# A change to a kernel

A Trainium2 kernel in raw Bass. Each change is traced through the code before it is run; then its result is given, and at the end why.

## The inputs

From the reference program:

~~~python
D_MODEL = 1024
BATCH = 1
SEQ = 512
DEPTH = 1
DEC_BATCH = 1
DEC_SEQ = 256
PAST_LEN = 128
D_MIX = D_MODEL
ATTN_WIDTH = D_MIX // 2
POOL_WIDTH = D_MIX - ATTN_WIDTH
V_HEAD_DIM = 128
MLA_HEADS = ATTN_WIDTH // V_HEAD_DIM
QK_NOPE_DIM = 128
QK_ROPE_DIM = 64
QK_DIM = QK_NOPE_DIM + QK_ROPE_DIM
Q_LORA_RANK = 384
KV_LORA_RANK = 256
ROPE_THETA = 10000.0
Q_BLOCK = 128
POOL_WINDOWS = (2, 4, 8, 16)
N_POOL_GROUPS = len(POOL_WINDOWS)
POOL_CH = POOL_WIDTH // N_POOL_GROUPS
IN_WIDTH = Q_LORA_RANK + KV_LORA_RANK + QK_ROPE_DIM + POOL_WIDTH
N_GROUPS = 4
EXPERTS_PER_GROUP = 8
N_EXPERTS = N_GROUPS * EXPERTS_PER_GROUP
TOP_K = 2
EXPERT_HIDDEN = 256
EPS = 1e-6
kernel_name = "hymba_mla_pool_hmoe_encoder"
_drawn_inputs = setup_inputs
def setup_inputs(seed: int = 0) -> dict:
    key = jax.random.key(seed)
    ks = jax.random.split(key, 22)
    f32 = jnp.float32
    def nrm(k, shape, fan_in):
        return jax.random.normal(k, shape, f32) * (fan_in ** -0.5)
    def gain(k, shape):
        return 1.0 + 0.1 * jax.random.normal(k, shape, f32)
    return {
        "x_prompt": jax.random.normal(ks[0], (BATCH, SEQ, D_MODEL), f32),
        "x_sample": jax.random.normal(ks[1], (DEC_BATCH, DEC_SEQ, D_MODEL), f32),
        "g_attn_norm": gain(ks[2], (DEPTH, D_MODEL)),
        "w_in": nrm(ks[3], (DEPTH, D_MODEL, IN_WIDTH), D_MODEL),
        "g_q_lat": gain(ks[4], (DEPTH, Q_LORA_RANK)),
        "g_kv_lat": gain(ks[5], (DEPTH, KV_LORA_RANK)),
        "w_uq": nrm(ks[6], (DEPTH, Q_LORA_RANK, MLA_HEADS * QK_DIM), Q_LORA_RANK),
        "w_ukv": nrm(ks[7], (DEPTH, KV_LORA_RANK, MLA_HEADS * (QK_NOPE_DIM + V_HEAD_DIM)), KV_LORA_RANK),
        "g_q_head": gain(ks[8], (DEPTH, QK_DIM)),
        "g_k_head": gain(ks[9], (DEPTH, QK_DIM)),
        "w_pool": nrm(ks[10], (DEPTH, N_POOL_GROUPS, POOL_CH, POOL_CH), POOL_CH),
        "pool_scale": gain(ks[11], (DEPTH, POOL_WIDTH)),
        "w_out": nrm(ks[12], (DEPTH, D_MIX, D_MODEL), D_MIX),
        "g_ffn_norm": gain(ks[13], (DEPTH, D_MODEL)),
        "w_group_router": nrm(ks[14], (DEPTH, D_MODEL, N_GROUPS), D_MODEL),
        "b_group_router": 0.01 * jax.random.normal(ks[15], (DEPTH, N_GROUPS), f32),
        "w_expert_router": nrm(ks[16], (DEPTH, D_MODEL, N_EXPERTS), D_MODEL),
        "b_expert_router": 0.01 * jax.random.normal(ks[17], (DEPTH, N_EXPERTS), f32),
        "w_gate": nrm(ks[18], (DEPTH, N_EXPERTS, D_MODEL, EXPERT_HIDDEN), D_MODEL),
        "w_up": nrm(ks[19], (DEPTH, N_EXPERTS, D_MODEL, EXPERT_HIDDEN), D_MODEL),
        "w_down": nrm(ks[20], (DEPTH, N_EXPERTS, EXPERT_HIDDEN, D_MODEL), EXPERT_HIDDEN),
    }
def setup_inputs(seed=0):
    import zlib
    import numpy as np
    out = dict(_drawn_inputs(seed))
    spreads = {}
    factors = {'g_q_lat': 3.152,
     'g_q_head': 3.731,
     'g_k_head': 3.481,
     'b_group_router': 46.914,
     'b_expert_router': 4.928}
    for name, (base, spread) in spreads.items():
        noise = np.random.default_rng([zlib.crc32(name.encode()), seed]).standard_normal(out[name].shape)
        drawn = base * np.exp(spread * noise) if base else spread * noise
        out[name] = __import__('jax').numpy.asarray(drawn.astype(out[name].dtype))
    for name, factor in factors.items():
        out[name] = (out[name] * factor).astype(out[name].dtype)
    return out
~~~

## The kernel

This version passes the check below. Parts that the changes do not touch are left out, as marked.

~~~python
from contextlib import ExitStack
import numpy as np
import concourse.bass as bass
from concourse import mybir
from concourse.alu_op_type import AluOpType as ALU
F32 = mybir.dt.float32
BF16 = mybir.dt.bfloat16
I32 = mybir.dt.int32
U32 = mybir.dt.uint32
ACT = mybir.ActivationFunctionType
AX = mybir.AxisListType
P = 128
D = 1024
KD = D // P
SEQS = (512, 256)
T = sum(SEQS)
NT = T // P
FIRST = (0, SEQS[0] // P)
TILES = tuple(s // P for s in SEQS)
H = 4
DN, DR, DV = 128, 64, 128
DQK = DN + DR
RQ, RKV = 384, 256
KQ, KKV = RQ // P, RKV // P
NU = 512
NG, GC = 4, 128
IN_W = RQ + RKV + DR + NU
WINDOWS = (2, 4, 8, 16)
HALO = max(WINDOWS) // 2
BANDW = P + 2 * HALO
EG, EPG = 4, 8
E = EG * EPG
FH = 256
LANE = 64
PAIRS = E // 2
PASSES = T // LANE
BLOCK = 2 * LANE * PAIRS
ROW = D + E
EPS = 1e-6
SCALE = float(DQK) ** -0.5
BIG = 1e30
C_ID, C_LTRI, C_COS, C_SIN = 0, P, 2 * P, 2 * P + 4 * DR
C_IOTA = C_SIN + 4 * DR
C_EBASE = C_IOTA + E
C_W = C_EBASE + E
def host_constants():
# ... lines 47 to 60 left out
    s = 3 * P
    for g, w in enumerate(WINDOWS):
        full = np.zeros((s, s), np.float64)
        for t in range(s):
# ... lines 65 to 72 left out
    tokens = (np.arange(P)[:, None] + P * np.arange(NT)[None, :]).astype(np.int32)
    slots = np.broadcast_to((T + np.arange(2 * LANE))[None, :, None], (PASSES, 2 * LANE, PAIRS))
    slots = np.ascontiguousarray(slots.reshape(-1, 1).astype(np.int32))
    zeros = np.zeros((P, ROW), np.float32)
    return {"consts": c, "band": band.reshape(P, -1), "tokens": tokens, "slots": slots, "zeros": zeros}
def build(nc, a, out):
    table = nc.dram_tensor("token_rows", [T + P, ROW], F32, kind="Internal").ap()
    slot_table = nc.dram_tensor("slot_tokens", [PASSES * BLOCK, 1], I32, kind="Internal").ap()
    ctx = ExitStack()
    with ctx:
        def sem(name):
            return ctx.enter_context(nc.semaphore(name))
        def region(size, *groups):
            got = []
            for group in groups:
                with ExitStack() as one:
                    used = 0
                    for name, shape, dt in group:
                        got.append(one.enter_context(nc.sbuf_tensor(name, shape, dt)))
                        used += (int(np.prod(shape[1:])) * (2 if dt == BF16 else 4) + 31) // 32 * 32
                    assert used <= size, (group[0][0], used, size)
            hold = group[0][0] + "_region"
            ctx.enter_context(nc.sbuf_tensor(hold, [P, size // 4], F32))
            return got
        (consts, bf_consts, g_attn, g_lat, g_nope, g_pool, r_bias, tok_ids, neg_half, idx_pos, counts_i,
         m_sum, w_router) = region(
            6 * 1024,
            [("consts_sb", [P, C_W], F32), ("bf_consts", [P, 2, P], BF16), ("g_attn", [P, KD], F32),
             ("g_lat", [P, KQ + KKV], F32), ("g_nope", [P, 2], F32), ("g_pool", [P, NG], F32),
             ("r_bias", [EG + E, 1], F32), ("tok_ids", [P, NT], I32), ("neg_half", [P, 8], F32),
             ("idx_pos", [P, NT, 2], I32), ("counts_i", [1, 4, PAIRS], I32), ("m_sum", [P, 2, E], BF16),
             ("w_router", [P, KD, EG + E], F32)])
        W_BYTES = 2 * (2 * KD * FH + 2 * D) * 4
        (w0,) = region(W_BYTES, [("expert_w0", [P, 2, 3, 2 * D], F32)])
        (qT, kT, w_in, _, w_out, w2, xT, s_act, hid, hT) = region(
            2 * H * T * 4 + KD * IN_W * 4,
            [("qT", [P, H, T], F32), ("kT", [P, H, T], F32), ("w_in_sb", [P, KD, IN_W], F32)],
            [("under_w_out", [P, 2 * H * T], F32), ("w_out_sb", [P, KD, D], F32)],
            [("expert_w2", [P, 2, 3, 2 * D], F32), ("xT", [P, 2, KD, P], F32), ("s_act", [P, 2, FH], F32),
             ("hid", [P, 2, 2, P], F32), ("hT", [P, 2, 2, P], F32)])
        (rT, v_sb, u_sb, x_res, h_sb, rows, a2T, g_ffn, route_f, route_u, h_junk,
         g_rows, more_rows, y_sb, idx_all, idx_now, gate) = region(
            3 * H * T * 4,
            [("rT", [P, 4, T], F32), ("v_sb", [P, NT, H * DV], F32), ("u_sb", [P, NT, NU], F32)],
            [("x_res", [P, D], F32), ("h_sb", [P, 2, D], F32), ("rows", [P, 2, ROW], F32),
             ("a2T", [P, KD, P], F32), ("g_ffn", [P, D], F32), ("route_f", [P, 420], F32),
             ("route_u", [P, 24], U32), ("h_junk", [P, D], F32)],
            [("g_rows", [P, 3, ROW], F32), ("more_rows", [P, ROW], F32), ("y_sb", [P, 4, D], F32),
             ("idx_all", [P, PAIRS + 1], I32), ("idx_now", [P, 7], I32), ("gate", [P, 4], F32)])
        (w_uq, w_ukv, x_sb, xn, aT, cn, cT, junk, q_n, q_x, q_r, k_n, k_raw, k_r, rope_t, rope_k, rope_tab, stats,
         p_sb, pT, dT, band, w_pool, a_stat, w1) = region(
            56064,
            [("w_uq_sb", [P, KQ, H * DQK], F32), ("w_ukv_sb", [P, KKV, H * (DN + DV)], F32),
             ("x_sb", [P, 2, D], F32), ("xn", [P, KD, P], F32), ("aT", [P, KD, P], F32),
             ("cn", [P, KQ + KKV, P], F32), ("cT", [P, KQ + KKV, P], F32), ("junk", [P, H * DQK], F32),
             ("q_n", [P, H, DN], F32), ("q_x", [P, H, DR], F32), ("q_r", [P, H, DR], F32),
             ("k_n", [P, H, DN], F32), ("k_raw", [P, DR], F32), ("k_r", [P, H, DR], F32),
             ("rope_t", [P, 2, H, DR], F32), ("rope_k", [P, DR], F32), ("rope_tab", [P, 4, 4, DR], F32),
             ("stats", [P, 48], F32)],
            [("p_sb", [P, 4, 512], F32), ("pT", [P, 2, 4, 512], F32), ("dT", [P, 2, T], F32),
             ("band_sb", [P, NG, 3, BANDW], F32), ("w_pool_sb", [P, NG, GC], F32), ("a_stat", [P, 4, 4], F32)],
            [("expert_w1", [P, 2, 3, 2 * D], F32)])
        weights = (w0, w1, w2)
        g_rope = q_x
        ps = ctx.enter_context(nc.psum_tensor("ps", [P, 8, 512], F32))
        ident = consts[:, C_ID:C_ID + P]
        iota = consts[:, C_IOTA:C_IOTA + E]
        ebase = consts[:, C_EBASE:C_EBASE + E]
        ones_bf, ltri_bf = bf_consts[:, 0, :], bf_consts[:, 1, :]
        consts_in, gains_in, setup_dram = sem("consts_in"), sem("gains_in"), sem("setup_dram")
        x_in = (sem("x_in0"), sem("x_in1"))
        w_in_in = [sem(f"w_in_in{n}") for n in range(3)]
        w_up_in, w_out_in, pool_in = sem("w_up_in"), sem("w_out_in"), sem("pool_in")
        x_res_in, g_ffn_in = sem("x_res_in"), sem("g_ffn_in")
        gu_in = [sem(f"gate_up_in{b}") for b in range(3)]
        dn_in = [sem(f"down_in{b}") for b in range(3)]
        neg_half_set, tables_set, bf_set = sem("neg_half_set"), sem("tables_set"), sem("bf_set")
        x_sq, x_ms, x_rstd, xn_done = sem("x_sq"), sem("x_ms"), sem("x_rstd"), sem("xn_done")
        x_tr, aT_done = sem("x_tr"), sem("aT_done")
        p1_done, p2_done, p3_done = sem("p1_done"), sem("p2_done"), sem("p3_done")
        c_sq, c_ms, c_rstd, cn_done, k_raw_done = sem("c_sq"), sem("c_ms"), sem("c_rstd"), sem("cn_done"), sem("k_raw_done")
        c_tr, cT_done, u_done = sem("c_tr"), sem("cT_done"), sem("u_done")
        q_mm, kv_mm, q_sq, q_ss, q_ms, q_rstd = (sem(n) for n in ("q_mm", "kv_mm", "q_sq", "q_ss", "q_ms", "q_rstd"))
        k_sq, k_ss, k_ms, k_eps, k_rstd, v_done = (sem(n) for n in ("k_sq", "k_ss", "k_ms", "k_eps", "k_rstd", "v_done"))
        qn_done, qx_done, kn_done, rope_step, qr_done, kr_done = (
            sem(n) for n in ("qn_done", "qx_done", "kn_done", "rope_step", "qr_done", "kr_done"))
        qn_tr, kn_tr, r_tr, qT_done, kT_done, rT_done = (
            sem(n) for n in ("qn_tr", "kn_tr", "r_tr", "qT_done", "kT_done", "rT_done"))
        s_ready, row_max, neg_max, exp_done, recip_done, p_done, p_tr = (
            sem(n) for n in ("s_ready", "row_max", "neg_max", "exp_done", "recip_done", "p_done", "p_tr"))
        pT_act, pT_dve = sem("pT_act"), sem("pT_dve")
        pv_done, o_act, o_dve = sem("pv_done"), sem("o_act"), sem("o_dve")
        d_mm, dT_done, mix_mm, mix_done = sem("d_mm"), sem("dT_done"), sem("mix_mm"), sem("mix_done")
        o_mm, h_done, h_sq, h_ms, h_rstd, a2_done = (sem(n) for n in ("o_mm", "h_done", "h_sq", "h_ms", "h_rstd", "a2_done"))
# ... lines 167 to 172 left out
        class PassSignals:
            def __init__(self, prefix, o):
                self.o = o
                self.gathered = [sem(f"{prefix}gathered{b}") for b in range(3 if o == 0 else 1)]
                self.x_tr, self.x_act, self.x_dve = sem(prefix + "x_tr"), sem(prefix + "x_act"), sem(prefix + "x_dve")
                self.gu_mm, self.silu_done = sem(prefix + "gu_mm"), sem(prefix + "silu_done")
                self.gate_done, self.hid_done = sem(prefix + "gate_done"), sem(prefix + "hid_done")
                self.h_tr, self.hT_done, self.y_mm = sem(prefix + "h_tr"), sem(prefix + "hT_done"), sem(prefix + "y_mm")
                self.y_act, self.y_dve, self.added = sem(prefix + "y_act"), sem(prefix + "y_dve"), sem(prefix + "added")
        main, over = PassSignals("main_", 0), PassSignals("more_", 1)
        pair_done = sem("pair_done")
        dma_go = sem("dma_go")
        over_idx_in = sem("more_idx_in")
        def w_gu(b, lane, k):
            return weights[b][:, lane, 0:2, k * FH:(k + 1) * FH]
        def w_dn(b, lane, k, n):
            return weights[b][:, lane, 2, k * D + n * 512:k * D + (n + 1) * 512]
        units = [(s, hp, qt) for s in range(2) for hp in range(2) for qt in range(TILES[s])]
        last_of_head = [m for m, (s, hp, qt) in enumerate(units) if qt == TILES[s] - 1]
        def x_dram(i):
            s = 0 if i < FIRST[1] else 1
            r = (i - FIRST[s]) * P
            return a["x_prompt" if s == 0 else "x_sample"][0, r:r + P, :]
        def load_pair(sp, j, b):
            for lane in range(2):
                e = PAIRS * lane + j
                for n, name in enumerate(("w_gate", "w_up")):
                    src = a[name][0, bass.ds(e, 1)].rearrange("e (p k) f -> p (e k f)", k=KD)
                    sp.dma_start(weights[b][:, lane, n, :], src).then_inc(gu_in[b], 16)
            for lane in range(2):
                e = PAIRS * lane + j
                src = a["w_down"][0, bass.ds(e, 1)].rearrange("e (p k) d -> p (e k d)", k=2)
                sp.dma_start(weights[b][:, lane, 2, :], src).then_inc(dn_in[b], 16)
        def pe_y_free(pe, j):
            if isinstance(j, int) and j == 0:
                return
            pe.wait_ge(main.y_act, j)
            pe.wait_ge(main.y_dve, j)
        def run_pairs(eng, pair):
            for b in range(3):
                pair(b, 0, b, False)
            with eng.Fori(1, PAIRS // 3) as i:
                for b in range(3):
                    pair(3 * i + b, i, b, False)
            pair(PAIRS - 1, PAIRS // 3, 0, True)
        def passes_counter(eng):
            before = eng.alloc_register("more_before")
            eng.reg_mov(before, 0)
            def run(j, again):
                todo = eng.value_load(counts_i[0:1, 3, bass.ds(j, 1)], min_val=0, max_val=PASSES - 1)
                with eng.If(todo > 0):
                    with eng.Fori(1, todo + 1) as p:
                        n = eng.snap(before)
                        again(n, p)
                        eng.reg_add(before, before, 1)
            return run
        def y_free(eng, q, n):
            if q is over:
                if not (isinstance(n, int) and n == 0):
                    eng.wait_ge(over.added, 16 * n)
            elif not (isinstance(n, int) and n < 3):
                eng.wait_ge(main.added, 16 * (n - 2))
        def pT_copy(eng, m, u):
            s, hp, qt = units[m]
            eng.wait_ge(p_tr, 2 * m + u + 1)
            g = sum(1 for x in last_of_head if x < m)
            if g >= 1:
                eng.wait_ge(pv_done, 2 * g)
            dst = pT[:, u, 0:TILES[s], qt * P:(qt + 1) * P]
            src = ps[:, 4 + u, 0:SEQS[s]].rearrange("p (c t) -> p c t", c=TILES[s])
            if u == 0:
                eng.activation(dst, src, ACT.Copy).then_inc(pT_act, 1)
            else:
                eng.tensor_copy(dst, src).then_inc(pT_dve, 1)
        def o_copy(eng, m, u):
            s, hp, qt = units[m]
            eng.wait_ge(pv_done, 2 * last_of_head.index(m) + u + 1)
            dst = qT[:, 2 * hp + u, FIRST[s] * P:FIRST[s] * P + SEQS[s]]
            if u == 0:
                eng.activation(dst, ps[:, 6, 0:SEQS[s]], ACT.Copy).then_inc(o_act, 1)
            else:
                eng.tensor_copy(dst, ps[:, 7, 0:SEQS[s]]).then_inc(o_dve, 1)
        N_GAINS = 17
        block = ctx.enter_context(nc.Block())
        @block.sync
        def _(sp):
            sp.dma_start(x_sb[:, 0, :], x_dram(0)).then_inc(x_in[0], 16)
            sp.dma_start(consts[:, :], a["consts"]).then_inc(consts_in, 16)
            w_in_d = a["w_in"][0].rearrange("(p k) n -> p k n", k=KD)
            cuts = (0, RQ, RQ + RKV + DR, IN_W)
            sp.dma_start(w_in[:, :, 0:cuts[1]], w_in_d[:, :, 0:cuts[1]]).then_inc(w_in_in[0], 16)
            gains = [
                (g_attn[:, :], a["g_attn_norm"][0].rearrange("(p k) -> p k", k=KD)),
                (g_lat[:, 0:KQ], a["g_q_lat"][0].rearrange("(p k) -> p k", k=KQ)),
                (g_lat[:, KQ:], a["g_kv_lat"][0].rearrange("(p k) -> p k", k=KKV)),
# ... lines 268 to 272 left out
                (tok_ids[:, :], a["tokens"]),
                (w_router[:, :, 0:EG], a["w_group_router"][0].rearrange("(p k) n -> p k n", k=KD)),
                (w_router[:, :, EG:], a["w_expert_router"][0].rearrange("(p k) n -> p k n", k=KD)),
            ]
            half = DR // 2
            for n, name in enumerate(("g_q_head", "g_k_head")):
                g = a[name][0:1, DN:DQK]
                gains += [(g_rope[:, 2 * n, :], g.partition_broadcast(P)),
                          (g_rope[:, 2 * n + 1, 0:half], g[:, half:DR].partition_broadcast(P)),
                          (g_rope[:, 2 * n + 1, half:DR], g[:, 0:half].partition_broadcast(P))]
            with nc.allow_non_contiguous_dma(reason="a few hundred short rows"):
                for dst, src in gains:
                    sp.dma_start(dst, src).then_inc(gains_in, 16)
            assert len(gains) == N_GAINS
            sp.dma_start(w_in[:, :, cuts[1]:cuts[2]], w_in_d[:, :, cuts[1]:cuts[2]]).then_inc(w_in_in[1], 16)
            sp.dma_start(x_sb[:, 1, :], x_dram(1)).then_inc(x_in[1], 16)
            sp.dma_start(w_in[:, :, cuts[2]:cuts[3]], w_in_d[:, :, cuts[2]:cuts[3]]).then_inc(w_in_in[2], 16)
            sp.dma_start(w_uq[:, :, :], a["w_uq"][0].rearrange("(p k) n -> p k n", k=KQ)).then_inc(w_up_in, 16)
            sp.dma_start(w_ukv[:, :, :], a["w_ukv"][0].rearrange("(p k) n -> p k n", k=KKV)).then_inc(w_up_in, 16)
            sp.dma_start(slot_table.rearrange("(a b) c -> a (b c)", a=P),
                         a["slots"].rearrange("(a b) c -> a (b c)", a=P)).then_inc(setup_dram, 16)
            sp.dma_start(table[T:T + P, :], a["zeros"]).then_inc(setup_dram, 16)
            sp.dma_start(out[T:T + P, :], a["zeros"][:, 0:D]).then_inc(setup_dram, 16)
            load_pair(sp, 0, 0)
            for i in range(2, NT):
                sp.wait_ge(xn_done, i - 1)
                sp.dma_start(x_sb[:, i % 2, :], x_dram(i)).then_inc(x_in[i % 2], 16)
            sp.wait_ge(p3_done, NT)
            sp.dma_start(w_out[:, :, :], a["w_out"][0].rearrange("(k p) n -> p k n", p=P)).then_inc(w_out_in, 16)
            sp.wait_ge(kv_mm, NT)
            sp.wait_ge(r_tr, NT)
            sp.wait_ge(qT_done, NT)
            sp.wait_ge(kT_done, NT)
            sp.wait_ge(rT_done, NT)
            sp.wait_ge(v_done, NT)
            sp.dma_start(band[:, :, :, :], a["band"].rearrange("p (g k c) -> p g k c", g=NG, k=3)).then_inc(pool_in, 16)
            sp.dma_start(w_pool[:, :, :], a["w_pool"][0].rearrange("g c d -> c g d")).then_inc(pool_in, 16)
            sp.wait_ge(d_mm, NG)
            sp.dma_start(x_res[:, :], x_dram(0)).then_inc(x_res_in, 16)
            sp.dma_start(g_ffn[:, :], a["g_ffn_norm"].partition_broadcast(P)).then_inc(g_ffn_in, 16)
            sp.wait_ge(mix_mm, NG)
            sp.wait_ge(dT_done, 2 * NG)
            load_pair(sp, 1, 1)
            for i in range(NT):
                sp.wait_ge(h_done, 2 * (i + 1))
                sp.dma_start(out[i * P:(i + 1) * P, :], h_sb[:, i % 2, :]).then_inc(h_stored, 16)
                if i + 1 < NT:
                    sp.dma_start(x_res[:, :], x_dram(i + 1)).then_inc(x_res_in, 16)
                else:
                    load_pair(sp, 2, 2)
                sp.wait_ge(gates_done, i + 1)
                sp.dma_start(table[i * P:(i + 1) * P, :], rows[:, i % 2, :]).then_inc(rows_stored, 16)
            sp.wait_ge(slots_stored, 2 * NT * 16)
            sp.wait_ge(counts_done, 1)
            sp.dma_start(idx_all[:, 0:PAIRS], slot_table[0:BLOCK, :].rearrange("(s j) c -> s (j c)", j=PAIRS)).then_inc(idx_in, 16)
            with nc.allow_non_contiguous_dma(reason="128 indices"):
                sp.dma_start(idx_all[:, PAIRS:], a["slots"][0:BLOCK, :].rearrange("(s j) c -> s (j c)", j=PAIRS)[:, 0:1]).then_inc(idx_in, 16)
            def refill(j, b):
                sp.wait_ge(main.y_mm, j - 2)
                sp.wait_ge(pair_done, j - 2)
                load_pair(sp, j, b)
            with sp.Fori(1, PAIRS // 3) as i:
                for b in range(3):
                    refill(3 * i + b, b)
            refill(PAIRS - 1, 0)
        @block.tensor
        def _(pe):
            def x_transposes(i):
                pe.wait_ge(xn_done, i + 1)
                if i >= 1:
                    pe.wait_ge(aT_done, 2 * i)
                if i >= 2:
                    pe.wait_ge(cT_done, i - 1)
                if i == 0:
                    pe.wait_ge(consts_in, 16)
                for k in range(KD):
                    mm = pe.transpose(ps[:, k // 4, (k % 4) * P:(k % 4 + 1) * P], xn[:, k, :], ident)
                    if k % 4 == 3:
                        mm.then_inc(x_tr, 1)
            def project(i, n, bank, lo, hi, done):
                pe.wait_ge(w_in_in[n], 16)
                for k in range(KD):
                    mm = pe.matmul(ps[:, bank, 0:hi - lo], aT[:, k, :], w_in[:, k, lo:hi], start=(k == 0), stop=(k == KD - 1))
                mm.then_inc(done, 1)
            def head_transposes(i, src, ready, done):
                pe.wait_ge(ready, i + 1)
                for h in range(H):
                    mm = pe.transpose(ps[:, 7, h * P:(h + 1) * P], src[:, h, :], ident)
                mm.then_inc(done, 1)
            def rope_transposes(i):
                pe.wait_ge(qr_done, i + 1)
                pe.wait_ge(kr_done, i + 1)
                pe.wait_ge(kT_done, i + 1)
                for n, src in enumerate((q_r, k_r)):
                    flat = src[:, :, :].rearrange("t h r -> t (h r)")
                    for hp in range(2):
                        mm = pe.transpose(ps[:, 7, (2 * n + hp) * P:(2 * n + hp + 1) * P], flat[:, hp * P:(hp + 1) * P], ident)
                mm.then_inc(r_tr, 1)
# ... lines 371 to 440 left out
            def p_transposes(m):
                s, hp, qt = units[m]
                if m >= 1:
                    pe.wait_ge(pT_act, m)
                    pe.wait_ge(pT_dve, m)
                for u in range(2):
                    pe.wait_ge(p_done, 2 * m + u + 1)
                    for c in range(TILES[s]):
                        mm = pe.transpose(ps[:, 4 + u, c * P:(c + 1) * P], p_sb[:, (2 * m + u) % 4, c * P:(c + 1) * P], ident)
                    mm.then_inc(p_tr, 1)
# ... lines 451 to 485 left out
            def mix(g):
                pe.wait_ge(dT_done, 2 * (g + 1))
                if g == 0:
                    pe.wait_ge(o_act, len(last_of_head))
                    pe.wait_ge(o_dve, len(last_of_head))
                if g >= 2:
                    pe.wait_ge(mix_done, 2 * (g - 1))
                for s in range(2):
                    mm = pe.matmul(ps[:, 4 + 2 * (g % 2) + s, 0:SEQS[s]], w_pool[:, g, :],
                                   dT[:, g % 2, FIRST[s] * P:FIRST[s] * P + SEQS[s]], start=True, stop=True)
                mm.then_inc(mix_mm, 1)
# ... lines 497 to 504 left out
            def out_half(i, n):
                if i >= 2:
                    pe.wait_ge(h_done, 2 * (i - 1))
                for c in range(KD):
                    src = qT if c < H else kT
                    mm = pe.matmul(ps[:, 2 * (i % 2) + n, :], src[:, c % H, i * P:(i + 1) * P],
                                   w_out[:, c, n * 512:(n + 1) * 512], start=(c == 0), stop=(c == KD - 1))
                mm.then_inc(o_mm, 1)
            def row_transposes(i):
                pe.wait_ge(a2_done, i + 1)
                if i >= 1:
                    pe.wait_ge(a2T_done, 2 * i)
                for k in range(KD):
                    mm = pe.transpose(ps[:, 4 + k // 4, (k % 4) * P:(k % 4 + 1) * P], rows[:, i % 2, k * P:(k + 1) * P], ident)
                mm.then_inc(a2_tr, 1)
            def logits(i):
                pe.wait_ge(a2T_done, 2 * (i + 1))
                if i >= 1:
                    pe.wait_ge(pos_done, i)
                for k in range(KD):
                    mm = pe.matmul(ps[0:EG + E, 6, 0:P], w_router[:, k, :], a2T[:, k, :], start=(k == 0), stop=(k == KD - 1))
                mm.then_inc(lg_mm, 1)
                pe.wait_ge(lg_bias, i + 1)
                if i >= 1:
                    pe.wait_ge(mask_done, i)
                pe.transpose(ps[:, 7, 0:EG + E], route_f[0:EG + E, 0:P], consts[0:EG + E, C_ID:C_ID + EG + E]).then_inc(lg_tr, 1)
            def ranks(i):
                pe.wait_ge(mask_done, i + 1)
                pe.matmul(ps[:, 6, 128:128 + E], ones_bf, m_sum[:, 0, :], start=True, stop=False)
                pe.matmul(ps[:, 6, 128:128 + E], ltri_bf, m_sum[:, 1, :], start=False, stop=True).then_inc(rank_mm, 1)
# ... lines 535 to 549 left out
            pe.wait_ge(counts_done, 1)
            def gather_transposes(q, src, landed, uses):
                pe.wait_ge(landed, 16 * uses)
                banks = 0 if q is main else 6
                for k in range(KD):
                    mm = pe.transpose(ps[:, banks + k // 4, (k % 4) * P:(k % 4 + 1) * P], src[:, k * P:(k + 1) * P], ident)
                mm.then_inc(q.x_tr, 1)
            def gate_up(q, b, n):
                pe.wait_ge(q.x_act, n + 1)
                pe.wait_ge(q.x_dve, n + 1)
                for k in range(KD):
                    for lane in range(2):
                        r = slice(lane * LANE, (lane + 1) * LANE)
                        mm = pe.matmul(ps[r, 2, :].rearrange("p (g f) -> p g f", g=2), xT[:, q.o, k, r], w_gu(b, lane, k),
                                       start=(k == 0), stop=(k == KD - 1))
                mm.then_inc(q.gu_mm, 1)
            def hidden_transposes(q, n):
                pe.wait_ge(q.hid_done, n + 1)
                for k in range(2):
                    mm = pe.transpose(ps[:, 3, k * P:(k + 1) * P], hid[:, q.o, k, :], ident)
                mm.then_inc(q.h_tr, 1)
            def down(q, b, n):
                pe.wait_ge(q.hT_done, n + 1)
                for half in range(2):
                    for k in range(2):
                        for lane in range(2):
                            r = slice(lane * LANE, (lane + 1) * LANE)
                            mm = pe.matmul(ps[r, 4 + half, :], hT[:, q.o, k, r], w_dn(b, lane, k, half),
                                           start=(k == 0), stop=(k == 1))
                mm.then_inc(q.y_mm, 1)
            more_passes = passes_counter(pe)
            def pair(j, i, b, last):
                pe.wait_ge(gu_in[b], 64 * (i + 1))
                gate_up(main, b, j)
                if not last:
                    nb = (b + 1) % 3
                    gather_transposes(main, g_rows[:, nb, :], main.gathered[nb], i + 1 if b < 2 else i + 2)
                hidden_transposes(main, j)
                pe.wait_ge(dn_in[b], 32 * (i + 1))
                pe_y_free(pe, j)
                down(main, b, j)
                def again(n, p):
                    gather_transposes(over, more_rows[:, :], over.gathered[0], n + 1)
                    gate_up(over, b, n)
                    hidden_transposes(over, n)
                    pe.wait_ge(main.y_act, j + 1)
                    pe.wait_ge(main.y_dve, j + 1)
                    down(over, b, n)
                    pe.wait_ge(over.y_act, n + 1)
                    pe.wait_ge(over.y_dve, n + 1)
                more_passes(j, again)
                pe.nop().then_inc(pair_done, 1)
            gather_transposes(main, g_rows[:, 0, :], main.gathered[0], 1)
            run_pairs(pe, pair)
        @block.scalar
        def _(act):
            def norm_x(i):
                act.wait_ge(x_in[i % 2], 16 * (i // 2 + 1))
                if i >= 1:
                    act.wait_ge(x_tr, 2 * i)
                act.activation(xn[:, :, :].rearrange("t k p -> t (k p)"), x_sb[:, i % 2, :], ACT.Square,
                               accum_out=stats[:, 0:1]).then_inc(x_sq, 1)
                act.wait_ge(x_rstd, i + 1)
                act.activation(xn[:, :, :].rearrange("t k p -> t p k"), x_sb[:, i % 2, :].rearrange("t (p k) -> t p k", k=KD),
                               ACT.Copy, scale=stats[:, 2:3]).then_inc(xn_done, 1)
            def heads_out(i, col, dst, tr, done):
                act.wait_ge(tr, i + 1)
                act.activation(dst[:, :, i * P:(i + 1) * P], ps[:, 7, :].rearrange("p (h t) -> p h t", h=H), ACT.Copy,
                               scale=g_nope[:, col:col + 1]).then_inc(done, 1)
# ... lines 619 to 662 left out
            act.wait_ge(rT_done, NT)
            for m, (s, hp, qt) in enumerate(units):
                n = SEQS[s]
                for u in range(2):
# ... lines 667 to 685 left out
            def route_exps(i):
                act.wait_ge(neg_g, i + 1)
                if i >= 1:
                    act.wait_ge(gates_done, i)
                act.activation(route_f[:, 160:164], route_f[:, 128:132], ACT.Exp, bias=route_f[:, 176:177],
                               accum_out=route_f[:, 177:178]).then_inc(g_exp, 1)
                act.wait_ge(e_diff, i + 1)
                act.activation(route_f[:, 179:180], route_f[:, 178:179], ACT.Exp).then_inc(e_exp, 1)
# ... lines 694 to 708 left out
            def x_copy(q, n):
                act.wait_ge(q.x_tr, n + 1)
                bank = 0 if q is main else 6
                act.activation(xT[:, q.o, 0:4, :], ps[:, bank, :].rearrange("p (k t) -> p k t", k=4), ACT.Copy).then_inc(q.x_act, 1)
            def silu(q, n):
                act.wait_ge(q.gu_mm, n + 1)
                act.activation(s_act[:, q.o, :], ps[:, 2, 0:FH], ACT.Silu).then_inc(q.silu_done, 1)
            def y_copy(q, n, buf):
                act.wait_ge(q.y_mm, n + 1)
                y_free(act, q, n)
                act.activation(y_sb[:, buf, 0:512], ps[:, 4, :], ACT.Copy).then_inc(q.y_act, 1)
            more_passes = passes_counter(act)
            def pair(j, i, b, last):
                silu(main, j)
                if not last:
                    x_copy(main, j + 1)
                y_copy(main, j, b)
                def again(n, p):
                    x_copy(over, n)
                    silu(over, n)
                    y_copy(over, n, 3)
                more_passes(j, again)
# ... lines 731 to 733 left out
        def _(dve):
            steps = {"rope": 0, "route": 0}
            def link(kind, signal, ins):
                steps[kind] += 1
                ins.then_inc(signal, 1)
                dve.wait_ge(signal, steps[kind])
# ... lines 740 to 749 left out
            def aT_copy(i):
                for half in range(2):
                    dve.wait_ge(x_tr, 2 * i + half + 1)
                    if i >= 1 and half == 0:
                        dve.wait_ge(p3_done, i)
                    dve.tensor_tensor(aT[:, 4 * half:4 * half + 4, :], ps[:, half, :].rearrange("p (k t) -> p k t", k=4),
                                      g_attn[:, 4 * half:4 * half + 4].unsqueeze(2).to_broadcast([P, 4, P]),
                                      ALU.mult).then_inc(aT_done, 1)
            def rotate(x, o, n, pt, heads, done):
                half = DR // 2
                t = rope_t[:, :, 0:heads, :]
                cos = rope_tab[:, 2 * n, pt, :].unsqueeze(1).to_broadcast([P, heads, DR])
                lo = rope_tab[:, 2 * n + 1, pt, 0:half].unsqueeze(1).to_broadcast([P, heads, half])
                hi = rope_tab[:, 2 * n + 1, pt, half:DR].unsqueeze(1).to_broadcast([P, heads, half])
                dve.tensor_tensor(t[:, 0], x, cos, ALU.mult)
                dve.tensor_tensor(t[:, 1, :, 0:half], x[:, :, half:DR], lo, ALU.mult)
                link("rope", rope_step, dve.tensor_tensor(t[:, 1, :, half:DR], x[:, :, 0:half], hi, ALU.mult))
                return dve.tensor_tensor(o, t[:, 0], t[:, 1], ALU.add)
# ... lines 768 to 847 left out
            RF = route_f
# ... lines 849 to 851 left out
            def residual(i):
                dve.wait_ge(x_res_in, 16 * (i + 1))
                if i >= 2:
                    dve.wait_ge(h_stored, 16 * (i - 1))
                    dve.wait_ge(a2_done, i - 1)
                    dve.wait_ge(h_sq, i - 1)
                for n in range(2):
                    dve.wait_ge(o_mm, 2 * i + n + 1)
                    dve.tensor_tensor(h_sb[:, i % 2, n * 512:(n + 1) * 512], ps[:, 2 * (i % 2) + n, :], x_res[:, n * 512:(n + 1) * 512],
                                      ALU.add).then_inc(h_done, 1)
            def second_norm(i):
                dve.wait_ge(h_rstd, i + 1)
                if i >= 2:
                    dve.wait_ge(rows_stored, 16 * (i - 1))
                    dve.wait_ge(a2_tr, i - 1)
                dve.scalar_tensor_tensor(out=rows[:, i % 2, 0:D].rearrange("t (k p) -> t p k", k=KD),
                                         in0=h_sb[:, i % 2, :].rearrange("t (p k) -> t p k", k=KD), scalar=route_f[:, 402:403],
                                         in1=g_ffn[:, :].rearrange("t (p k) -> t p k", k=KD), op0=ALU.mult, op1=ALU.mult).then_inc(a2_done, 1)
            def bias_logits(i):
                dve.wait_ge(lg_mm, i + 1)
                if i >= 1:
                    dve.wait_ge(lg_tr, i)
                dve.tensor_scalar(RF[0:EG + E, 0:P], ps[0:EG + E, 6, 0:P], r_bias[:, 0:1], None, ALU.add).then_inc(lg_bias, 1)
            def route(i):
                def step(ins):
                    link("route", route_step, ins)
# ... lines 878 to 911 left out
                def step(ins):
                    link("route", route_step, ins)
# ... lines 914 to 952 left out
            link("route", route_step, dve.tensor_copy(counts_i[0:1, 0, :], RF[0:1, 288:288 + PAIRS]))
            dve.tensor_scalar(counts_i[0:1, 3, :], counts_i[0:1, 0, :], 6, None, ALU.arith_shift_right).then_inc(counts_done, 1)
            dve.wait_ge(counts_done, 1)
            def x_copy(q, n):
                dve.wait_ge(q.x_tr, n + 1)
                bank = 1 if q is main else 7
                dve.tensor_copy(xT[:, q.o, 4:8, :], ps[:, bank, :].rearrange("p (k t) -> p k t", k=4)).then_inc(q.x_dve, 1)
            def gates(q, src, j, n, g):
                for lane in range(2):
                    r = slice(lane * LANE, (lane + 1) * LANE)
                    dve.tensor_copy(gate[r, g:g + 1], src[r, bass.ds(j + D + PAIRS * lane, 1)]).then_inc(q.gate_done, 1)
            def hidden(q, n, g):
                dve.wait_ge(q.silu_done, n + 1)
                dve.wait_ge(q.gate_done, 2 * (n + 1))
                dve.scalar_tensor_tensor(out=hid[:, q.o, :, :].rearrange("t k p -> t p k"),
                                         in0=s_act[:, q.o, :].rearrange("t (p k) -> t p k", k=2), scalar=gate[:, g:g + 1],
                                         in1=ps[:, 2, FH:2 * FH].rearrange("t (p k) -> t p k", k=2),
                                         op0=ALU.mult, op1=ALU.mult).then_inc(q.hid_done, 1)
            def hT_copy(q, n):
                dve.wait_ge(q.h_tr, n + 1)
                dve.tensor_copy(hT[:, q.o, :, :], ps[:, 3, 0:FH].rearrange("p (k t) -> p k t", k=2)).then_inc(q.hT_done, 1)
            def y_copy(q, n, buf):
                dve.wait_ge(q.y_mm, n + 1)
                y_free(dve, q, n)
                dve.tensor_copy(y_sb[:, buf, 512:1024], ps[:, 5, :]).then_inc(q.y_dve, 1)
            more_passes = passes_counter(dve)
            def pair(j, i, b, last):
                hidden(main, j, b)
                if not last:
                    nb = (b + 1) % 3
                    dve.wait_ge(main.gathered[nb], 16 * (i + 1 if b < 2 else i + 2))
                    gates(main, g_rows[:, nb, :], j + 1, j + 1, nb)
                    x_copy(main, j + 1)
                hT_copy(main, j)
                y_copy(main, j, b)
                def again(n, p):
                    dve.wait_ge(over.gathered[0], 16 * (n + 1))
                    gates(over, more_rows[:, :], j, n, 3)
                    x_copy(over, n)
                    hidden(over, n, 3)
                    hT_copy(over, n)
                    y_copy(over, n, 3)
                more_passes(j, again)
            dve.wait_ge(main.gathered[0], 16)
            gates(main, g_rows[:, 0, :], 0, 0, 0)
            x_copy(main, 0)
            run_pairs(dve, pair)
        @block.gpsimd
        def _(pool):
            pool.memset(neg_half[:, :], -0.5).then_inc(neg_half_set, 1)
            pool.wait_ge(neg_half_set, 1)
            S = stats
            def x_part(i):
                pool.wait_ge(x_sq, i + 1)
                pool.tensor_scalar(S[:, 1:2], S[:, 0:1], 1.0 / D, EPS, ALU.mult, ALU.add).then_inc(x_ms, 1)
                pool.wait_ge(x_ms, i + 1)
                if i >= 1:
                    pool.wait_ge(xn_done, i)
                pool.tensor_tensor(S[:, 2:3], S[:, 1:2], neg_half[:, 0:1], ALU.pow).then_inc(x_rstd, 1)
# ... lines 1012 to 1037 left out
            def fill_slots(i):
                pool.wait_ge(pos_done, i + 1)
                for c in range(2):
                    pool.indirect_dma_start(
                        out=slot_table, out_offset=bass.IndirectOffsetOnAxis(ap=idx_pos[:, i, c:c + 1], axis=0),
                        in_=tok_ids[:, i:i + 1], in_offset=None).then_inc(slots_stored, 16)
            for i in range(NT):
# ... lines 1045 to 1056 left out
            pool.wait_ge(h_stored, 16 * NT)
            pool.wait_ge(counts_done, 1)
            def gather(dst, idx, done):
                pool.indirect_dma_start(out=dst, out_offset=None, in_=table,
                                        in_offset=bass.IndirectOffsetOnAxis(ap=idx, axis=0)).then_inc(done, 16)
            def ready(*waits):
                for signal, value in waits:
                    pool.wait_ge(signal, value)
                pool.sem_inc(dma_go, 1)
            def set_idx(col, j):
                pool.tensor_copy(idx_now[:, col:col + 1], idx_all[:, bass.ds(j, 1)]).then_inc(idx_set, 1)
            def gather_pair(j, b, count):
                set_idx(b, j)
                ready((idx_set, count))
                gather(g_rows[:, b, :], idx_now[:, b:b + 1], main.gathered[b])
            def add_rows(q, n, buf, idx):
                pool.indirect_dma_start(out=out, out_offset=bass.IndirectOffsetOnAxis(ap=idx, axis=0),
                                        in_=y_sb[:, buf, :], in_offset=None, compute_op=ALU.add).then_inc(q.added, 16)
            more_passes = passes_counter(pool)
            def pair(j, i, b, last):
                if not last:
                    if not (isinstance(j, int) and j == 0):
                        pool.wait_ge(main.x_tr, j)
                        pool.wait_ge(main.gate_done, 2 * j)
                    gather_pair(j + 2, (b + 2) % 3, 2 * j + 3)
                set_idx(3 + b, j)
                waits = [(idx_set, add_count(j)), (main.y_act, j + 1), (main.y_dve, j + 1)]
                if not (isinstance(j, int) and j == 0):
                    waits.append((main.added, 16 * j))
                ready(*waits)
                add_rows(main, j, b, idx_now[:, 3 + b:4 + b])
                def again(n, p):
                    src = slot_table.rearrange("(a s j) c -> a s (j c)", s=2 * LANE, j=PAIRS)
                    with nc.allow_non_contiguous_dma(reason="128 indices"):
                        pool.dma_start(idx_now[:, 6:7], src[bass.ds(p, 1), :, bass.ds(j, 1)].rearrange("a s c -> (a s) c")).then_inc(over_idx_in, 16)
                    ready((over_idx_in, 16 * (n + 1)))
                    gather(more_rows[:, :], idx_now[:, 6:7], over.gathered[0])
                    ready((over.y_act, n + 1), (over.y_dve, n + 1), (main.added, 16 * (j + 1)))
                    add_rows(over, n, 3, idx_now[:, 6:7])
                    pool.wait_ge(over.added, 16 * (n + 1))
                more_passes(j, again)
            def add_count(j):
                return 2 * PAIRS + 1 if isinstance(j, int) and j == PAIRS - 1 else 2 * j + 4
            gather_pair(0, 0, 1)
            gather_pair(1, 1, 2)
            run_pairs(pool, pair)
            pool.wait_ge(main.added, 16 * PAIRS)
            pool.wait_ge(main.gathered[PAIRS % 3], 16 * (PAIRS // 3 + 1))
_INS = ["x_prompt", "x_sample", "g_attn_norm", "w_in", "g_q_lat", "g_kv_lat", "w_uq", "w_ukv", "g_q_head", "g_k_head",
        "w_pool", "pool_scale", "w_out", "g_ffn_norm", "w_group_router", "b_group_router", "w_expert_router",
        "b_expert_router", "w_gate", "w_up", "w_down"]
def kernel(**inputs):
    import concourse.bacc as _bacc
    from concourse.bass_utils import run_bass_kernel_spmd as _run
    nc = _bacc.Bacc("TRN2", target_bir_lowering=False, num_devices=1)
    arrays, args = {}, {}
    named = {name: inputs[name] for name in _INS}
    named.update(host_constants())
    for name, x in named.items():
        x = np.ascontiguousarray(x)
        arrays[f"in_{name}"] = x
        args[name] = nc.dram_tensor(f"in_{name}", x.shape, mybir.dt.from_np(x.dtype), kind="ExternalInput").ap()
    out = nc.dram_tensor("out", [T + P, D], F32, kind="ExternalOutput").ap()
# ... lines 1120 to 1124 left out
~~~

## The check

Each version is built for the chip and then run in the instruction-level simulator with its race detector on. The run must end, and the outputs must be finite and agree with the reference within bounds. A version can fail by a data race, a semaphore race, a deadlock, NaN or inf, wrong values, a read of memory that it has not written, or a refusal by the build. The simulator fills memory that was never written with NaN and refuses most reads of bytes that still belong to an earlier tile.

## Change 1, to the kernel above

~~~diff
--- before.py
+++ after.py
@@ -193,16 +193,14 @@
             s = 0 if i < FIRST[1] else 1
             r = (i - FIRST[s]) * P
             return a["x_prompt" if s == 0 else "x_sample"][0, r:r + P, :]
-        def load_pair(sp, j, b):
-            for lane in range(2):
-                e = PAIRS * lane + j
-                for n, name in enumerate(("w_gate", "w_up")):
-                    src = a[name][0, bass.ds(e, 1)].rearrange("e (p k) f -> p (e k f)", k=KD)
-                    sp.dma_start(weights[b][:, lane, n, :], src).then_inc(gu_in[b], 16)
-            for lane in range(2):
-                e = PAIRS * lane + j
-                src = a["w_down"][0, bass.ds(e, 1)].rearrange("e (p k) d -> p (e k d)", k=2)
-                sp.dma_start(weights[b][:, lane, 2, :], src).then_inc(dn_in[b], 16)
+        def load_pair(sp, j, b, parts=range(6), gu=0):
+            for n in parts:
+                lane, what = (n // 2, n % 2) if n < 4 else (n - 4, 2)
+                if n >= 3:
+                    sp.wait_ge(gu_in[b], gu + 16 * (n - 2))
+                name, k = ("w_gate", "w_up", "w_down")[what], 2 if what == 2 else KD
+                src = a[name][0, bass.ds(PAIRS * lane + j, 1)].rearrange("e (p k) f -> p (e k f)", k=k)
+                sp.dma_start(weights[b][:, lane, what, :], src).then_inc(dn_in[b] if what == 2 else gu_in[b], 16)
         def pe_y_free(pe, j):
             if isinstance(j, int) and j == 0:
                 return
@@ -319,7 +317,7 @@
                 if i + 1 < NT:
                     sp.dma_start(x_res[:, :], x_dram(i + 1)).then_inc(x_res_in, 16)
                 else:
-                    load_pair(sp, 2, 2)
+                    load_pair(sp, 2, 2, range(2))
                 sp.wait_ge(gates_done, i + 1)
                 sp.dma_start(table[i * P:(i + 1) * P, :], rows[:, i % 2, :]).then_inc(rows_stored, 16)
             sp.wait_ge(slots_stored, 2 * NT * 16)
@@ -327,14 +325,15 @@
             sp.dma_start(idx_all[:, 0:PAIRS], slot_table[0:BLOCK, :].rearrange("(s j) c -> s (j c)", j=PAIRS)).then_inc(idx_in, 16)
             with nc.allow_non_contiguous_dma(reason="128 indices"):
                 sp.dma_start(idx_all[:, PAIRS:], a["slots"][0:BLOCK, :].rearrange("(s j) c -> s (j c)", j=PAIRS)[:, 0:1]).then_inc(idx_in, 16)
-            def refill(j, b):
+            load_pair(sp, 2, 2, range(2, 6))
+            def refill(j, i, b):
                 sp.wait_ge(main.y_mm, j - 2)
                 sp.wait_ge(pair_done, j - 2)
-                load_pair(sp, j, b)
+                load_pair(sp, j, b, gu=64 * i)
             with sp.Fori(1, PAIRS // 3) as i:
                 for b in range(3):
-                    refill(3 * i + b, b)
-            refill(PAIRS - 1, 0)
+                    refill(3 * i + b, i, b)
+            refill(PAIRS - 1, PAIRS // 3, 0)
         @block.tensor
         def _(pe):
             def x_transposes(i):
@@ -1072,8 +1071,22 @@
             def add_rows(q, n, buf, idx):
                 pool.indirect_dma_start(out=out, out_offset=bass.IndirectOffsetOnAxis(ap=idx, axis=0),
                                         in_=y_sb[:, buf, :], in_offset=None, compute_op=ALU.add).then_inc(q.added, 16)
-            more_passes = passes_counter(pool)
+            def more_gather(j, p, n):
+                src = slot_table.rearrange("(a s j) c -> a s (j c)", s=2 * LANE, j=PAIRS)
+                with nc.allow_non_contiguous_dma(reason="128 indices"):
+                    pool.dma_start(idx_now[:, 6:7], src[bass.ds(p, 1), :, bass.ds(j, 1)].rearrange("a s c -> (a s) c")).then_inc(over_idx_in, 16)
+                ready((over_idx_in, 16 * (n + 1)))
+                gather(more_rows[:, :], idx_now[:, 6:7], over.gathered[0])
+            def more_add(j, n):
+                ready((over.y_act, n + 1), (over.y_dve, n + 1), (main.added, 16 * (j + 1)))
+                add_rows(over, n, 3, idx_now[:, 6:7])
+                pool.wait_ge(over.added, 16 * (n + 1))
+            before = pool.alloc_register("more_before")
+            pool.reg_mov(before, 0)
             def pair(j, i, b, last):
+                todo = pool.value_load(counts_i[0:1, 3, bass.ds(j, 1)], min_val=0, max_val=PASSES - 1)
+                with pool.If(todo > 0):
+                    more_gather(j, 1, pool.snap(before))
                 if not last:
                     if not (isinstance(j, int) and j == 0):
                         pool.wait_ge(main.x_tr, j)
@@ -1085,16 +1098,15 @@
                     waits.append((main.added, 16 * j))
                 ready(*waits)
                 add_rows(main, j, b, idx_now[:, 3 + b:4 + b])
-                def again(n, p):
-                    src = slot_table.rearrange("(a s j) c -> a s (j c)", s=2 * LANE, j=PAIRS)
-                    with nc.allow_non_contiguous_dma(reason="128 indices"):
-                        pool.dma_start(idx_now[:, 6:7], src[bass.ds(p, 1), :, bass.ds(j, 1)].rearrange("a s c -> (a s) c")).then_inc(over_idx_in, 16)
-                    ready((over_idx_in, 16 * (n + 1)))
-                    gather(more_rows[:, :], idx_now[:, 6:7], over.gathered[0])
-                    ready((over.y_act, n + 1), (over.y_dve, n + 1), (main.added, 16 * (j + 1)))
-                    add_rows(over, n, 3, idx_now[:, 6:7])
-                    pool.wait_ge(over.added, 16 * (n + 1))
-                more_passes(j, again)
+                with pool.If(todo > 0):
+                    with pool.If(todo > 1):
+                        with pool.Fori(1, todo) as p:
+                            n = pool.snap(before)
+                            more_add(j, n)
+                            more_gather(j, p + 1, n + 1)
+                            pool.reg_add(before, before, 1)
+                    more_add(j, pool.snap(before))
+                    pool.reg_add(before, before, 1)
             def add_count(j):
                 return 2 * PAIRS + 1 if isinstance(j, int) and j == PAIRS - 1 else 2 * j + 4
             gather_pair(0, 0, 1)
~~~

### Trace

**Step 1. Hunks.**
- `load_pair`: one loop over `parts`. For n = 3, 4, 5 the sync engine first waits on `gu_in[b]`. The destinations are still `weights[b]`, with semaphores `gu_in[b]` and `dn_in[b]`.
- Last row tile: pair 2 issues only parts 0 and 1.
- After the index loads: pair 2 issues parts 2 to 5. `refill` receives `i` and passes `gu=64 * i`.
- Gpsimd helpers: `again` is split into `more_gather` (`idx_now` column 6, `more_rows`, `over_idx_in`, `over.gathered[0]`) and `more_add` (`y_sb` buffer 3, `over.added`). `passes_counter(pool)` gives way to a local register.
- Gpsimd `pair`: the count is read first, the first overflow gather moves ahead of `gather_pair(j + 2, ...)`, and the later gathers form a loop.

**Step 2. Do the six parts name the same transfers?** `lane, what = (n // 2, n % 2) if n < 4 else (n - 4, 2)` gives (0,0), (0,1), (1,0), (1,1), (0,2), (1,2). That is gate and up of lane 0, gate and up of lane 1, then down of lanes 0 and 1, the old order. k is 8, 8 and 2. Each destination is 2048 floats, since 8·256 = 2·1024. Four transfers add 64 to `gu_in[b]` and two add 32 to `dn_in[b]`, so the tensor engine's `64 * (i + 1)` and `32 * (i + 1)` still mean everything has landed.

**Step 3. Can the new waits hang?** For n = 3, 4, 5 the thresholds are gu+16, gu+32, gu+48. Before them 3, 4 and 4 gate/up transfers have been issued, so at least 48, 64 and 64 will arrive.
- First load, slot 0: gu = 0, thresholds 16, 32, 48.
- Loop i = 1, slot 0, pair 3: gu = 64, thresholds 80, 96, 112; 112 to 128 arrive.
- Loop i = 4, slot 2, pair 14: gu = 256, the four earlier loads of slot 2 (2, 5, 8, 11) having given 256.
- Last, `refill(PAIRS - 1, PAIRS // 3, 0)`: pair 15, gu = 320, after loads 0, 3, 6, 9, 12, which gave 5·64.

The counts agree. These waits depend only on transfers already issued, so the sync queue always moves on.

**Step 4. Are those waits semaphore races?** At gu+16 three transfers of one semaphore may be in flight. The Trainium skill's DMA page warns that such an intermediate count does not say which transfer landed. Nothing reads or overwrites weight bytes because of the count: the next act is another load into a different lane or part. The only consumer waits for the full 64. So no data depends on which increments meet it.

Would the detector object to the wait itself? The printed code has a comparable wait: `dve.wait_ge(h_stored, 16 * (i - 1))`. At i = 2 it asks for 16 while store 1, issued after `h_done` 4, may also be in flight; no printed line makes store 1 wait for store 0. There `h_sb` is actually reused on the strength of the count, and that version passes. This does not prove that the detector accepts three in flight, but it is evidence about same-queue increments. A residual risk remains.

**Step 5. The split of pair 2.** Parts 0 and 1 are issued at i = 5, after `sp.wait_ge(h_done, 2 * (i + 1))`, as before. Parts 2 to 5 come later on the same engine, after `slots_stored` and `counts_done`, so their overwrite of the `qT`/`kT` region is only later. With default gu = 0, part 3 waits for 16 when parts 0 to 2 are issued. Could the delay form a cycle? `counts_done` is produced by the vector engine's routing, before the expert passes that read `w2`; the printed tensor code likewise waits for it before pair work. No cycle appears. The early `load_pair(sp, 0, 0)` now delays the x loads until weight transfers land, and those depend on nothing.

**Step 6. Refill guard.** `refill(3, 1, 0)` still waits for `main.y_mm` 1 and `pair_done` 1, so pair 0 and its overflow passes have finished with slot 0. For pair 15 both are 13, and pair 12 is done. The guard is intact.

**Step 7. Overflow counting by hand.** Take todo = 3 with `before` = 5.
- First `If`: `more_gather(j, 1, 5)`, waiting for `over_idx_in` 96.
- Loop p = 1: n = 5, add 5, gather block 2 as use 6, `before` = 6.
- p = 2: add 6, gather block 3 as use 7, `before` = 7.
- Tail: add 7, `before` = 8.

Blocks 1, 2, 3 match the old `Fori(1, todo + 1)`, and uses 5 to 7 match the other engines' n. With todo = 1 the inner `If(todo > 1)` skips the loop: one gather, one add. With 0 nothing runs. At todo = 11, p ends at 10 and p + 1 = 11, inside 12 blocks. `n` is snapped before `reg_add`, so it does not move under the second gather.

**Step 8. Is `more_rows` free when gathered early?** Within the loop, `more_add` ends with `pool.wait_ge(over.added, 16 * (n + 1))`. That add needed `over.y_act` and `over.y_dve`, which follow `down`, `hidden`, `gates` and the transposes of that same pass. So both readers of `more_rows` are done, and the add has finished with column 6. The tail `more_add` gives the same for the next pair's early gather.

**Step 9. The first early gather and the shared region.** In bytes, `more_rows` is 12672 to 16896; the earlier group's `rows` is 12288 to 20736. The gather used to follow pair 0's y copies; does losing that matter? The last readers of `rows` are the transposes and the table store. The transposes precede `a2T_done`, logits, ranks and hence the gates. `table` must be stored before `gather_pair(0, 0, 1)` may read it; the gpsimd waits for that are in lines left out, but the early gather comes after both initial gathers on the same engine, so it inherits them. The `slot_table` read follows likewise: `set_idx` needs `idx_all`, whose load followed `sp.wait_ge(slots_stored, 2 * NT * 16)`. Column 6 of `idx_now` is disjoint from columns 0 to 5.

**Step 10. Gather before main work, a deadlock?** The early gather waits only for its own index load. Then `main.x_tr` j needs gathers up to j − 1, issued earlier. The tensor engine's pair j needs gather j + 1, issued in pair j − 1. The overflow add waits for y copies whose inputs are gathered. No wait points backwards.

**Step 11. Order of accumulating writes to `out`.** The main add j waits for `main.added` 16·j; `more_add` waits for 16·(j + 1); the next pair follows `over.added`. Accumulates never overlap, as the Trainium skill's DMA page requires.

**Step 12. Register and build points.** `todo` is read after `pool.wait_ge(counts_done, 1)` and only tested, never written. A constant 1 in `bass.ds(p, 1)` gives the same shape. No buffer is added, so space is unchanged.

**Step 13. Weighing.** No fault was followed to a failure. The riskiest new access is the early write of `more_rows`, closed by `pool.wait_ge(over.added, 16 * (n + 1))` and, for the first, by its place behind the two initial gathers. The remaining doubt is a semaphore complaint about the intermediate `gu_in` waits. The forecast is a pass.

Verdict before the run: it passes the check (chance of passing: 76 in 100).

### Result

The version failed with a semaphore race.

~~~text
SemaphoreRace: SP (I-84) waits for semaphore $113 gate_up_in0 >= 16, which can be met by SP (I-80) (incremented it to 16) and also by SP (I-82) (incremented it to 48): on hardware the wait may pass after either.
~~~

## Trying a fix

The message says that SP's wait I-84 for `gate_up_in0` >= 16 can be met by I-80, which brings the count to 16, or by I-82, which brings it to 48. In `load_pair(sp, 0, 0)` parts 0, 1 and 2 are issued before part 3's wait, all on `gu_in[0]`. The line `sp.wait_ge(gu_in[b], gu + 16 * (n - 2))` counts one of the three. The other increments are ordered neither after the wait nor after the counted one. Part 4's wait for 32 likewise leaves 32 issued increments uncounted, and part 5's wait for 48 leaves 16, in every call. A repair must count every increment issued so far: 48, 64 and 64 above `gu`. This needs no new semaphore and leaves the tensor engine's waits alone.

~~~diff
--- before.py
+++ after.py
@@ -198,5 +198,5 @@
                 lane, what = (n // 2, n % 2) if n < 4 else (n - 4, 2)
                 if n >= 3:
-                    sp.wait_ge(gu_in[b], gu + 16 * (n - 2))
+                    sp.wait_ge(gu_in[b], gu + 16 * min(n, 4))
                 name, k = ("w_gate", "w_up", "w_down")[what], 2 if what == 2 else KD
                 src = a[name][0, bass.ds(PAIRS * lane + j, 1)].rearrange("e (p k) f -> p (e k f)", k=k)
~~~

Each wait now asks for exactly what has been issued on `gu_in[b]`, and the next increment follows the wait, so no uncounted increment can meet it. All three thresholds are reachable, also for pair 2's split load, and at most three loads of one call stay in flight. No space or semaphore is added. The remaining risk is a second fault in the rearranged overflow gathers, or in their register use; their printed waits appear to close it. Chance of passing: 85 in 100.

The patched version passed the check.

The run confirms that waits of 48, 64 and 64 above `gu` remove the semaphore race; it was not run on a chip. They add more order than needed: parts 0, 1 and 2 must land before part 3 is issued, so the rolling overlap is given up, and part 5's wait repeats part 4's. "A repair must count every increment" is too strong: separate semaphores per part would also do, with the tensor engine's waits changed to match.

## Why change 1 failed

The deciding rule is behind the message: where a wait counts DMA increments, an increment that it did not count must be ordered after the wait or after the increments that it did count. Before the change the sync engine never waited on these semaphores. The tensor engine waited for full totals, and refills stood behind `pair_done`.

On a chip only the pacing would loosen. No bytes depend on that wait: part 3 writes other bytes, and the tensor engine waits for the full `64 * (i + 1)`.

The trace in hindsight. Step 4 went wrong. It saw that "three transfers of one semaphore may be in flight", then weighed harm to data instead of the order of the increments. Three loads with no wait between them and a wait for 16 of 48 showed the fault before the run.

Its precedent, `dve.wait_ge(h_stored, 16 * (i - 1))`, is not comparable. An `x_res` load is queued behind store 0, and `residual(1)` waits for `x_res_in` 32 before `h_done` reaches 4 and store 1 is issued. The Trainium skill's DMA page says that a semaphore increment lands after every earlier write of its DMA engine, so the full count of that load implies that store 0's increments have landed, if both use the same engines. That chain, or a line left out, likely protected the passing kernel (not run). `load_pair` has no such link.

Steps 3 and 10 are right that nothing hangs, but an order of issue does not separate completions. The arithmetic of steps 2, 3, 6, 7 and 9 holds on recount, and the patched version passed with the rearranged gathers unchanged.

To carry over. When a change adds a wait for part of a DMA semaphore's total, count the transfers on that semaphore that can be in flight at the wait. If more than the awaited amount can arrive and nothing orders those transfers' completions, the wait is a semaphore race, even where no data depends on it.
